# A change to a kernel

A Trainium2 kernel in raw Bass. Each change is traced through the code before it is run; then its result is given, and at the end why.

## The inputs

From the reference program:

~~~python
D_MODEL = 1024
BATCH = 1
SEQ = 256
DEPTH = 2
CHUNK = 64
N_META = 16
EPS = 1e-6
GLA_HEADS = 4
GLA_DV = D_MODEL // 2 // GLA_HEADS
GLA_DK = GLA_DV // 2
GLA_LOWRANK = 16
GLA_TAU = 16.0
FOX_DH = 64
FOX_HEADS = D_MODEL // 2 // FOX_DH
Q_BLOCK = 128
FORGET_BIAS_INIT = 4.0
D_FF = 128 * (-(-8 * D_MODEL // (3 * 128)))
CONV_W = 3
GLA_WIDTH = GLA_HEADS * GLA_DV
FOX_WIDTH = FOX_HEADS * FOX_DH
MIX_WIDTH = GLA_WIDTH + FOX_WIDTH
IN_SIZES = (GLA_HEADS * GLA_DK, GLA_HEADS * GLA_DK, GLA_WIDTH, GLA_WIDTH, GLA_LOWRANK,
            FOX_WIDTH, FOX_WIDTH, FOX_WIDTH, FOX_HEADS)
N_IN = sum(IN_SIZES)
DEPTH_2 = 1
ATTN_HEADS = 8
ATTN_KV_HEADS = 2
ATTN_HEAD_DIM = 64
Q_PER_KV = ATTN_HEADS // ATTN_KV_HEADS
WINDOW = 128
ATTN_BLOCK = WINDOW
ATTN_WIDTH = ATTN_HEADS * ATTN_HEAD_DIM
KV_WIDTH = ATTN_KV_HEADS * ATTN_HEAD_DIM
HGRN_HEADS = 4
HGRN_KEY_DIM = 128
HGRN_VAL_DIM = 128
HGRN_WIDTH = HGRN_HEADS * HGRN_VAL_DIM
HGRN_KEY_WIDTH = HGRN_HEADS * HGRN_KEY_DIM
def setup_inputs(seed=0):
    out = dict(first_inputs(seed))
    for name, value in second_inputs(seed + 1).items():
        if name != "x":
            out[name + "_2"] = value
    return out
def setup_inputs(seed=0):
    import zlib
    import numpy as np
    out = dict(_drawn_inputs(seed))
    spreads = {}
    factors = {'gla_norm': 2.797,
     'ln1_pre_2': 4.45,
     'ln1_post_2': 8.0,
     'ln2_post_2': 36.013,
     'attn_sinks_2': 21.648,
     'attn_out_norm_2': 5.398,
     'hgrn_lb_2': 8.0,
     'hgrn_out_norm_2': 8.0,
     'b_router_group_2': 3.673,
     'b_router_expert_2': 6.757}
    for name, (base, spread) in spreads.items():
        noise = np.random.default_rng([zlib.crc32(name.encode()), seed]).standard_normal(out[name].shape)
        drawn = base * np.exp(spread * noise) if base else spread * noise
        out[name] = __import__('jax').numpy.asarray(drawn.astype(out[name].dtype))
    for name, factor in factors.items():
        out[name] = (out[name] * factor).astype(out[name].dtype)
    return out
~~~

## The kernel

This version passes the check below. Parts that the changes do not touch are left out, as marked.

~~~python
from contextlib import ExitStack
import concourse.bass as bass
from concourse import mybir
F32 = mybir.dt.float32
F32R = mybir.dt.float32r
BF16 = mybir.dt.bfloat16
I32 = mybir.dt.int32
U32 = mybir.dt.uint32
ALU = mybir.AluOpType
ACT = mybir.ActivationFunctionType
AX_X = mybir.AxisListType.X
P = 128
# ... lines 13 to 29 left out
NEXP = 32
CAP = 64
OVER = 8
NPAIR = NEXP // 2
WBUF = 12
SLOTS = 2 * T2
GLA_BANK = [0, 1, 4, 5]
GLA_U = [(4, 0, 0), (4, 256, 0), (5, 0, 1), (4, 0, 2), (5, 256, 1)]
SCORE_AT = [0, META, 2 * META + P]
HG_BANK = [5, 7]
SORT_BANK = [0, 1, 2, 3, 4, 5, 7, 6]
HEADS = [0, 4, 1, 5, 2, 6, 3, 7]
CW = 256
RAW = 4
SPLIT = 2
ADA = 4
BIG = 1.0e30
IN_AT = {"gq": 0, "gk": 256, "gv": 512, "gr": 1024, "glr": 1536, "fq": 1552, "fk": 2064, "fv": 2576, "ff": 3088}
IN_ORDER = [("fk", 0), ("fq", 0), ("fv", 0), ("fk", 1), ("fq", 1), ("fv", 1),
            ("gk", 0), ("gv", 0), ("gv", 1), ("gr", 0), ("gr", 1), ("gq", 0)]
IN2_AT = {"qa": 0, "ka": 512, "qh": 768, "fh": 1280, "ih": 1792, "gh": 2304}
IN2_ORDER = [("ka", 0), ("qa", 0), ("fh", 0), ("fh", 1), ("ih", 0), ("qa", 1), ("ih", 1), ("qh", 0), ("qh", 1),
             ("gh", 0), ("gh", 1)]
UP_FROM = [0] * (DEPTH - 1) + [META - 2]
DOWN_FROM = [0] * (DEPTH - 1) + [META]
DOWN_K = [(0, 8), (8, 7), (15, 7)]
ROWS = {}
def _rows():
    at = 0
    for name, n in (("conv_w", 3 * DEPTH * 2 * FT), ("conv_b", DEPTH * 2 * FT), ("attn_norm", 16), ("ffn_norm", 16),
                    ("gla_norm", 8), ("fox_norm", 8), ("final_norm", 8), ("c", 8), ("ln1_pre", 8), ("ln1_post", 8),
                    ("ln2_pre", 8), ("ln2_post", 8), ("b_ada", 48), ("attn_out_norm", 4), ("hgrn_lb", 8),
                    ("hgrn_out_norm", 4)):
        ROWS[name] = (at, n)
        at += n
    return at
NROWS = _rows()
RBLK = -(-NROWS // P)
def gemm_groups():
    out = []
    for l in range(DEPTH):
        out += [("in", l, i) for i in range(len(IN_ORDER))]
        out += [("out", l, i) for i in range(4)]
        out += [("up", l, i) for i in range(FT)]
        out += [("down", l, i) for i in range(4)]
    out += [("in2", 0, i) for i in range(len(IN2_ORDER))]
    out += [("out2", 0, i) for i in range(4)]
    return out
GROUPS = gemm_groups()
def bank_pairs():
    pair, prev, last = {}, {}, {}
    for no, (kind, l, i) in enumerate(GROUPS):
        nth = i + {"out": 0, "up": 4, "down": 4 + FT}.get(kind, 0)
        b = 2 * (i % 2) if kind in ("in", "in2") else (2, 0, 4, 2)[i] if kind == "out2" else (2, 0, 4)[nth % 3]
        pair[kind, l, i], prev[kind, l, i] = b, last.get(b)
        last[b] = (kind, l, i)
    return pair, prev
# ... lines 87 to 93 stand in the diff
    return (f,) + PHASES[f] if 0 <= f < len(PHASES) else (None, None, None)
def y_order():
    out = []
    for p in range(len(PAIRS) + 1):
        if p:
            out.append(PAIRS[p - 1])
        f, q, kind = phase_at(p)
        if kind == "dn":
            out.append(OVERS[q])
    return out
Y_ORDER = y_order()
CHUNKS = [(g, j) for g in GROUPS for j in range(3 if g[0] == "down" else 1)]
EXPERTS_AT = len(CHUNKS)
CHUNKS += [((kind, 0, e), 0) for ab in PAIRS for kind in ("ga", "gb", "dn") for e in ab]
CHUNK_NO = {c: n for n, c in enumerate(CHUNKS)}
SLOT = [n % SPLIT for n in range(EXPERTS_AT)]
class Signal:
    def __init__(self, sem, order, known):
        self.sem, self.order, self.known = sem, order, known
    @staticmethod
    def flat(key):
        return sum((Signal.flat(k) if isinstance(k, tuple) else (k,) for k in key), ())
    def event(self, *key):
        self.order.append(self.flat(key))
        return 1
    def after(self, *key):
        return 1 if self.known is None else self.known[self.flat(key)] + 1
def build(nc, A, out, spread, known):
    orders = {}
    with ExitStack() as ctx:
        def sem(name):
            return ctx.enter_context(nc.semaphore(name))
        def signal(name):
            orders[name] = []
            numbers = None if known is None else {k: n for n, k in enumerate(known[name])}
            return Signal(sem("s_" + name), orders[name], numbers)
        top = [-(-nc.sbuf_base // 64) * 64]
        def sb(name, shape, dt=F32, at=None):
            n = 2 if dt == BF16 else 4
            for s in shape[1:]:
                n *= s
            if at is None:
                off, top[0] = top[0], top[0] + -(-n // 32) * 32
            else:
                off, at[0] = at[0], at[0] + -(-n // 32) * 32
                assert at[0] <= at[1], name
            return nc.alloc_sbuf_tensor_at(name, list(shape), dt, offset=off)
        raw = [sb(f"raw{i}", [P, 8, CW]) for i in range(RAW)]
        whi_at = top[0]
        whi = [sb(f"whi{i}", [P, 8, CW], F32R) for i in range(SPLIT)]
        wlo_at = top[0]
        wlo = [sb(f"wlo{i}", [P, 8, CW], F32R) for i in range(SPLIT)]
        ada_at = top[0]
        ada = [sb(f"ada{i}", [P, D]) for i in range(ADA)]
        m = [ada_at, ada_at + 2 * 8 * CW * 4]
        wx = [sb(f"wx{i}", [P, 8, CW], at=m) for i in range(2)]
        XT = sb("XT", [P, KT, T])
        XN_at = top[0]
        XN = sb("XN", [P, KT, T])
        xhi_at = top[0]
        xhi = sb("xhi", [P, KT, T], F32R)
        xlo_at = top[0]
        xlo = sb("xlo", [P, KT, T], F32R)
        mix_at = top[0]
        hhi, hlo = sb("hhi", [P, FT, T], F32R), sb("hlo", [P, FT, T], F32R)
        mix_end = top[0]
        sq_at = top[0]
# ... lines 161 to 166 stand in the diff
        identb, causal = sb("identb", [P, P], BF16), sb("causal", [P, P], BF16)
        same_at = top[0]
        same_c = sb("same_c", [P, P])
        restart = sb("restart", [P, T2])
        onesrow = sb("onesrow", [40, T])
        sel = sb("sel", [72, FOX_H], F32R)
# ... lines 173 to 178 stand in the diff
        wa1 = sb("wa1", [17, DEPTH, 256])
        bfo = sb("bfo", [40, DEPTH])
        wr = sb("wr", [P, KT, 36])
        rows44 = sb("rows44", [1, 44])
        bc44 = sb("bc44", [P, 44])
        epst = sb("epst", [P, 1])
        mod = sb("mod", [P, 48])
        gsc = sb("gsc", [P, 4, KT])
        cact = sb("cact", [P, KT])
        lbt = sb("lbt", [P, 4, 8])
        tok4 = sb("tok4", [P, 2, 2])
        late_at = top[0]
        adr = sb("adr", [P, D])
        pq_at = top[0]
        cv = sb("cv", [P, 2, 2, T])
        hf = sb("hf", [P, 2, T])
        keT, kdT = sb("keT", [P, HG_H, T2]), sb("kdT", [P, HG_H, T2])
        late_end = top[0]
        glr1 = sb("glr1", [17, T])
        negc = sb("negc", [72, T], F32R)
        nmx, psm, pri = sb("nmx", [P, 24]), sb("psm", [P, 24]), sb("pri", [P, 24])
        assert top[0] <= nc.sbuf_usable_end
        m = [mix_at, mix_end]
        gvt, fvt = sb("gvt", [P, 3, 512], at=m), sb("fvt", [P, 3, 512], at=m)
        ft = sb("ft", [P, 2, T], at=m)
        gqT, grT = sb("gqT", [P, 2, T], at=m), sb("grT", [P, 4, T], at=m)
        fqT, fkT = sb("fqT", [P, 4, T], at=m), sb("fkT", [P, 4, T], at=m)
        PTs, PTm = sb("PTs", [P, 2, PT_AT[2]], at=m), sb("PTm", [TAIL, 2, TAIL], at=m)
        la, kd, ST = sb("la", [P, 3, 256], at=m), sb("kd", [P, 3, 256], at=m), sb("ST", [P, 2, 5, P], at=m)
        dec = sb("dec", [P, 8], at=m)
        m = [pq_at, pq_at + 4 * 6 * T]
        Pq = sb("Pq", [P, 2, 3, T], at=m)
        m = [pq_at + 4 * 6 * T, late_end]
        part_sum = sb("part_sum", [P, 2, T], at=m)
        fz, fl = (sb(n, [40, T], at=m)[32:40, :] for n in ("fz", "fl"))
        fc = sb("fc", [72, T], at=m)[64:72, :]
        m = [mix_at, mix_end]
        xs, prm = sb("xs", [P, 3, D], at=m), sb("prm", [P, RBLK, P], at=m)
        m = [mix_at, mix_end]
        qh, fh, gh, kh = (sb(n, [P, HG_H, T2], at=m) for n in ("qh", "fh", "gh", "kh"))
        bb, ih = sb("bb", [P, HG_H, T2], at=m), sb("ih", [P, 2, 512], at=m)
        qaT, kaT, vaT = sb("qaT", [P, 4, T2], at=m), sb("kaT", [P, T2], at=m), sb("vaT", [P, T2], at=m)
        ke, At, va = sb("ke", [P, 2, HG_H, P], at=m), sb("At", [P, 2, HG_H, P], at=m), sb("va", [P, 2, P], at=m)
        P2, PT2 = sb("P2", [P, 2, 384], at=m), sb("PT2", [P, 2, 384], at=m)
        m = [ada_at, ada_at + 2 * 8 * CW * 4]
        SS = sb("SS", [P, 7, HG_H, P], at=m)
# ... lines 225 to 237 stand in the diff
        m = [sq_at, sq_at + 16 * T]
        at_rank = sb("at_rank", [P, 2, 2, 2 * P], at=m)
        m = [Xs_at, P_at]
        yl = sb("yl", [P, 2, 2, D], at=m)
        m = [late_at, late_end]
        small_at = m[0]
        htk_at = m[0]
        htk_hi, htk_lo = sb("htk_hi", [P, 2, D], F32R, at=m), sb("htk_lo", [P, 2, D], F32R, at=m)
        nbS = sb("nbS", [NEXP, P], at=m)
        found = sb("found", [P, OVER, 3], at=m)
        rp = sb("rp", [P, 2, 2, 2], at=m)
        offi = sb("offi", [P, NEXP + OVER], I32, at=m)
        wrow = sb("wrow", [P, OVER], U32, at=m)
        wrow_f, wskip = sb("wrow_f", [P, OVER], at=m), sb("wskip", [P, OVER], at=m)
        dest = sb("dest", [P, len(Y_ORDER)], U32, at=m)
        inv, skip = sb("inv", [P, len(Y_ORDER)], at=m), sb("skip", [P, len(Y_ORDER)], at=m)
        ss = sb("ss", [P, 2], at=m)
        m = [htk_at, htk_at + 16 * D]
        sg, hu = sb("sg", [P, 256], at=m), sb("hu", [P, 256], at=m)
        hut = sb("hut", [P, 2, 2, P], at=m)
        sg_o, hu_o, hut_o = sb("sg_o", [P, 256], at=m), sb("hu_o", [P, 256], at=m), sb("hut_o", [P, 2, P], at=m)
        prod_o = nc.alloc_sbuf_tensor_at("prod_o", [P, OVER, 3, 3 * NEXP], F32, offset=m[0])
        assert m[0] + 4 * OVER * 9 * NEXP <= m[1]
        wo = [sb("wo0", [P, 8 * CW], at=m)]
        def over_tile(name, like, shape, dt=F32):
            at = [like[0], like[0] + like[1]]
            return sb(name, shape, dt, at=at)
        over_whi, over_wlo = ([over_tile(f"over_{n}{i}", (at + 4 * 8 * CW * i, 4 * 8 * CW), [P, 8, CW]) for i in range(SPLIT)]
# ... lines 266 to 271 stand in the diff
        tri = over_tile("tri", (same_at, 4 * P), [P, P])
        ps = [ctx.enter_context(nc.psum_tensor(f"ps{i}", [P, 512], F32)) for i in range(8)]
        SUM = ps[7][:, 64:64 + T]
        s_raw = [sem(f"s_raw{i}") for i in range(RAW)]
        s_ada = [sem(f"s_ada{i}") for i in range(ADA)]
        s_wx = [sem(f"s_wx{i}") for i in range(6)]
# ... lines 278 to 283 stand in the diff
        s_xt = signal("xt")
        s_convolved = signal("convolved")
        s_mixout = signal("mixout")
        s_normed = signal("normed")
        s_scaled = signal("scaled")
        s_mixed = signal("mixed")
        s_scaled_n = signal("scaled_n")
        s_scaled2 = signal("scaled2")
        s_mixed2 = signal("mixed2")
        s_post = signal("post")
        s_averaged = signal("averaged")
        s_logged = signal("logged")
        s_squared = signal("squared")
        s_summed = signal("summed")
        s_w_used = signal("w_used")
        s_w_hi = signal("w_hi")
        s_x_hi = signal("x_hi")
        s_w_lo = signal("w_lo")
        s_x_lo = signal("x_lo")
        s_h_lo = signal("h_lo")
        s_filled = signal("filled")
        s_consts = signal("consts")
        s_ada_mul = signal("ada_mul")
        s_ada_used = signal("ada_used")
        s_cact = signal("cact")
        s_gated = signal("gated")
        s_params = signal("params")
        s_fz = signal("fz")
        s_fl_steps = signal("fl_steps")
        s_z = signal("z")
        s_gla_d = signal("gla_d")
        s_gla_o = signal("gla_o")
        s_nmax = signal("nmax")
        s_turned = signal("turned")
        s_pv = signal("pv")
        s_fox_o = signal("fox_o")
        s_hidden = signal("hidden")
        s_forget = signal("forget")
        s_cum = signal("cum")
        s_end_sub = signal("end_sub")
        s_hg_o = signal("hg_o")
        s_nmax2 = signal("nmax2")
        s_turned2 = signal("turned2")
        s_pv2 = signal("pv2")
        s_att_o = signal("att_o")
        s_r_sub = signal("r_sub")
        s_rooted = signal("rooted")
        s_prm_turned = signal("prm_turned")
        s_x_turned = signal("x_turned")
        s_bc = signal("bc")
        s_small_glr = signal("small_glr")
        s_lf = signal("lf")
        s_gla_e = signal("gla_e")
        s_gla_u = signal("gla_u")
        s_state = signal("state")
        s_scores = signal("scores")
# ... lines 340 to 451 left out
        def pieces(n):
            (kind, l, i), j = CHUNKS[n]
            dst = raw[n % RAW]
            if kind == "in":
                name, h = IN_ORDER[i]
                c0 = IN_AT[name] + CW * h
                return [(dst[:, :, :], kp(A["w_in"][l])[:, :, c0:c0 + CW])]
            if kind == "out":
                return [(dst[:, :, :], kp(A["w_out"][l])[:, :, CW * i:CW * (i + 1)])]
# ... lines 461 to 463 left out
            if kind == "down":
                k0, nk = DOWN_K[j]
                return [(dst[:, 0:nk, :], kp(A["w_down"][l])[:, k0:k0 + nk, CW * i:CW * (i + 1)])]
            if kind == "in2":
# ... lines 468 to 473 left out
                c0 = IN2_AT[name] + CW * h
                return [(dst[:, :, :], kp(w)[:, :, c0:c0 + CW])]
            if kind == "out2":
                cs = slice(CW * i, CW * (i + 1))
# ... lines 478 to 482 left out
        def expert_rows(kind):
            name = {"ga": "w_exp_gate_2", "gb": "w_exp_up_2", "dn": "w_exp_down_2"}[kind]
            return A[name].rearrange("l e (p j) n -> (l e p) (j n)", p=P)
        landed_at, total = [], [0] * RAW
        for n in range(EXPERTS_AT):
            total[n % RAW] += 16 * len(pieces(n))
            landed_at.append(total[n % RAW])
# ... lines 490 to 500 left out
        for name, src in row_srcs:
            at, cnt = ROWS[name]
            done = 0
            while done < cnt:
                b, r = divmod(at + done, P)
                k = min(cnt - done, P - r)
                row_dmas.append((prm[r:r + k, b, :], src[done:done + k, :]))
# ... lines 508 to 522 left out
        SMALL_ALL = 16 * len(small_dmas)
# ... lines 524 to 650 left out
        def gemm(pe, g, xkey, w, tokens=False, c0=0, order=range(8), between=None):
# ... lines 652 to 656 left out
            for j in js:
# ... lines 658 to 662 left out
                fresh = xkey is not None and g[2] == 0
# ... lines 664 to 666 left out
                if tokens:
                    tiles = [(ps[b + 1][:, 0:CW], 0), (ps[b][:, 0:CW], META), (ps[b][:, CW:2 * CW], META + P)] \
                        if w == T else [(ps[b][:, 0:CW], 0), (ps[b][:, CW:2 * CW], P)]
                    for no_, (dst, t0) in enumerate(tiles):
                        for k in range(8):
# ... lines 672 to 676 left out
                            if between is not None and (8 * no_ + k) % n_ == n_ - 1:
                                between((8 * no_ + k) // n_)
                else:
                    for at, k in enumerate(order[:nk]):
# ... lines 681 to 686 left out
                        if between is not None:
# ... lines 688 to 719 left out
        def _(sp):
# ... lines 721 to 735 left out
            for n in range(EXPERTS_AT, len(CHUNKS)):
# ... lines 737 to 739 left out
                sp.dma_start(ebuf[u], expert_rows(kind)[P * e:P * e + P, :]).then_inc(ebuf_sem[u], 16)
# ... lines 741 to 753 left out
        def _(pool):
            n_const = [0]
            def fill(t, v):
                pool.memset(t, v).then_inc(s_filled.sem, s_filled.event(n_const[0]))
                pool.wait_ge(s_filled.sem, s_filled.after(n_const[0]))
                n_const[0] += 1
            def keep(t, pattern, op, fill_, base, cm):
                pool.affine_select(out=t, in_=t, pattern=pattern, compare_op=op, fill=fill_,
# ... lines 762 to 764 left out
            fill(epst[:, :], EPS)
            fill(ident[:, :], 0.0)
            keep(ident[:, :], [[-1, P]], ALU.not_equal, 1.0, 0, 1)
            pool.memset(ones_d[:, :], 1.0 / D).then_inc(s_consts.sem, s_consts.event("ident"))
            fill(ones_1[:, :], 1.0)
            fill(ones_v[:, :], 1.0 / P)
            fill(ones_a[:, :], 1.0 / 512)
            fill(onesrow[:, :], 1.0)
            fill(glr1[:, :], 1.0)
            fill(wsm[:, :, :, 16:32], 0.0)
            fill(negc[:, :].bitcast(F32), 0.0)
            fill(sel[:, :].bitcast(F32), 0.0)
            fill(ones_f[:, :], 0.0)
            for b in range(2):
                pool_block = ones_f[64 * b:64 * b + 64, 64 * b:64 * b + 64]
                fill(pool_block, 1.0 / 64)
            fill(identb[:, :], 0.0)
            keep(identb[:, :], [[-1, P]], ALU.not_equal, 1.0, 0, 1)
            fill(causal[:, :], 0.0)
            keep(causal[:, :], [[-1, P]], ALU.is_ge, -BIG, 0, 1)
            fill(half[:, :], 0.0)
            for b in range(2):
                fill(half[64 * b:64 * b + 64, b:b + 1], 1.0)
            fill(after[:, :], 0.0)
            for b in range(2):
                blk = after[64 * b:64 * b + 64, 64 * b:64 * b + 64]
                fill(blk, 1.0)
                keep(blk, [[-1, 64]], ALU.is_gt, 0.0, 0, 1)
            pool.memset(restart[:, :], 1.0).then_inc(s_consts.sem, s_consts.event("first"))
            pool.wait_ge(s_consts.sem, s_consts.after("first"))
            for dst, src in small_dmas:
                pool.dma_start(dst, src).then_inc(s_small, 16)
            wv = kp(A["w_ada_2"][0])
            for n in range(6 * KT):
                c, k = divmod(n, KT)
                if n >= ADA:
                    pool.wait_ge(s_ada_mul.sem, s_ada_mul.after(n - ADA))
                pool.dma_start(ada[n % ADA][:, :], wv[:, k, D * c:D * c + D]).then_inc(s_ada[n % ADA], 16)
            fill(same_c[:, :], 0.0)
            for b in range(4):
                fill(same_c[32 * b:32 * b + 32, 32 * b:32 * b + 32], 1.0)
            keep(same_c[:, :], [[1, P]], ALU.is_ge, 0.0, 0, -1)
            fill(restart[:, :].rearrange("p (c t) -> p c t", t=HG_C)[:, :, 0:1], 0.0)
            fill(slope_i[:, :, :], 0.0)
            for h in range(ATT_H):
                keep(slope_i[:, h, :], [[-1, P]], ALU.not_equal, -(2.0 ** -(h + 1)), 0, 1)
            pool.iota(dist[:, :], pattern=[[-1, 2 * P]], base=P, channel_multiplier=1,
                                        allow_small_or_imprecise_dtypes=True).then_inc(s_filled.sem, s_filled.event(n_const[0]))
            pool.wait_ge(s_filled.sem, s_filled.after(n_const[0]))
            n_const[0] += 1
            keep(dist[:, :], [[-1, 2 * P]], ALU.is_ge, 2.0 ** 100, P, 1)
            keep(dist[:, :], [[1, 2 * P]], ALU.is_ge, 2.0 ** 100, -1, -1)
            pool.iota(iota32[:, :], pattern=[[1, NEXP]], base=0, channel_multiplier=0,
                                        allow_small_or_imprecise_dtypes=True).then_inc(s_filled.sem, s_filled.event(n_const[0]))
            pool.wait_ge(s_filled.sem, s_filled.after(n_const[0]))
            n_const[0] += 1
            product_done(pool, ("down", DEPTH - 1, 3))
            pool.memset(At[:, :, :, :], 0.0).then_inc(s_consts.sem, s_consts.event("second"))
            pool.wait_ge(s_a_copied.sem, s_a_copied.after(1))
            fill(tri[:, :], 1.0)
            keep(tri[:, :], [[1, P]], ALU.is_gt, 0.0, 0, -1)
            pool.wait_ge(s_scores2.sem, s_scores2.after(ATT_H - 1, 1))
            pool.iota(iota[:, :], pattern=[[1, SLOTS]], base=0, channel_multiplier=0,
                      allow_small_or_imprecise_dtypes=True).then_inc(s_filled.sem, s_filled.event(n_const[0]))
            pool.wait_ge(s_filled.sem, s_filled.after(n_const[0]))
            n_const[0] += 1
            pool.iota(tok4[:, :, :], pattern=[[P, 2], [T2, 2]], base=1, channel_multiplier=1,
                      allow_small_or_imprecise_dtypes=True).then_inc(s_filled.sem, s_filled.event(n_const[0]))
            pool.wait_ge(s_filled.sem, s_filled.after(n_const[0]))
            n_const[0] += 1
            pool.wait_ge(s_pv2.sem, s_pv2.after(ATT_H - 1))
            pool.wait_ge(s_mixed2.sem, s_mixed2.after(7))
            pool.memset(Xs[:, :, SLOTS:SLOTS + CAP], 0.0).then_inc(s_consts.sem, s_consts.event("third"))
# ... lines 838 to 850 stand in the diff
                pool.wait_ge(s_y_left.sem, s_y_left.after(y))
                pool.wait_ge(s_y_right.sem, s_y_right.after(y))
                pool.indirect_dma_start(out=spread[:, :], out_offset=bass.IndirectOffsetOnAxis(ap=dest[:, d:d + 1], axis=0),
                                        in_=Yb[:, y % 2, :], in_offset=None, bounds_check=SLOTS - 1,
                                        oob_is_err=False).then_inc(s_scat[y % 2], 16)
            pool.wait_ge(s_dest.sem, s_dest.after(0))
            for p in range(NPAIR + 1):
# ... lines 858 to 869 stand in the diff
                i = act.activation(dst, src, func, **k)
                if last:
                    i.then_inc(s_drained_act.sem, s_drained_act.event(g))
            for dst, src in row_dmas[1::2]:
                act.dma_start(dst, src).then_inc(s_prm, 16)
            for l in range(DEPTH):
                src = ("x0",) if l == 0 else ("d", 0)
                key = ("n1", l)
                if l == 0:
                    for k in range(KT):
                        act.wait_ge(s_xt.sem, s_xt.after(src, k))
                        stat_square(act, key, k, XT[:, k, :])
                        if k == 5:
                            split_hi(act, 0)
                    act.preload_act_table_set("natural_log_exp_and_others")
                stat_root(act, key)
                for k in range(KT):
                    act.wait_ge(s_normed.sem, s_normed.after(key, k))
                    x_hi(act, key, k, XN[:, k, :], T)
                if l == 0:
                    act.wait_ge(s_params.sem, s_params.after())
                    act.activation(cact[:, :], col("c", 0, 8), ACT.Silu).then_inc(s_cact.sem, s_cact.event())
                    act.preload_act_table_set("natural_log_exp_and_others")
                split_hi(act, CHUNK_NO[(("in", l, 0), 0)] + 1)
                def probabilities(s):
                    act.wait_ge(s_nmax.sem, s_nmax.after(l, s, 2))
                    if s >= 2:
                        act.wait_ge(s_turned.sem, s_turned.after(l, s - 2))
                    for q, (q0, qn) in enumerate(TOK):
                        c = s * 3 + q
                        act.activation(Pq[0:qn, s % 2, q, 0:q0 + qn], ps[4][0:qn, SCORE_AT[q]:SCORE_AT[q] + q0 + qn], ACT.Exp, bias=nmx[0:qn, c:c + 1], accum_out=psm[0:qn, c:c + 1]).then_inc(s_pexp.sem, s_pexp.event(l, s, q))
                def turned_copy(h):
                    act.wait_ge(s_turned.sem, s_turned.after(l, h))
                    if h >= 2:
                        act.wait_ge(s_pv.sem, s_pv.after(l, h - 2))
                    act.activation(PTm[:, h % 2, :], ps[5][0:TAIL, PT_AT[2]:PT_AT[2] + TAIL], ACT.Copy)
                    act.activation(PTs[:, h % 2, :], ps[5][:, 0:PT_AT[2]], ACT.Copy).then_inc(s_pt_copied.sem, s_pt_copied.event(l, h))
                def fox_square(j):
                    act.wait_ge(s_fox_o.sem, s_fox_o.after(l, j))
                    stat_square(act, ("f", l, j), 0, XN[:, 4 + j, :])
                def mix_hi(k):
                    act.wait_ge(s_mixed.sem, s_mixed.after(l, k))
                    x_hi(act, ("mix", l), k, XN[:, k, :], T)
                for i, (name, h) in enumerate(IN_ORDER):
                    g = ("in", l, i)
                    s = i - 2
                    b = pair(g)
                    full, mt = la[:, 1:3, :].rearrange("p t n -> p (t n)"), la[0:META, 0, :]
                    if name in ACT_DRAINS:
                        product_done(act, g)
                    if name in ("gv", "fv"):
                        for t in range(2):
                            o = act.activation(ft[:, t, :], ps[b + t][:, 0:T], ACT.Copy)
                        o.then_inc(s_drained_act.sem, s_drained_act.event("features", g))
                    elif name == "gr" and h == 0:
# ... lines 925 to 968 left out
                    if name in ("gv", "fv"):
                        act.wait_ge(s_turned.sem, s_turned.after("features", g))
                        t, big, small = (gvt, 1, 0) if name == "gv" else (fvt, 0, 2)
                        cs = slice(CW * h, CW * h + CW)
                        drain(g, t[:, big:big + 2, cs], ps[b][:, :].rearrange("p (t n) -> p t n", t=2), last=False)
                        drain(g, t[0:META, small, cs], ps[b + 1][0:META, 0:CW])
# ... lines 975 to 1081 left out
            for i, (name, h) in enumerate(IN2_ORDER):
# ... lines 1083 to 1097 left out
                elif name == "ih":
                    drain(g, ih[:, :, CW * h:CW * h + CW], ps[b][:, :].rearrange("p (t n) -> p t n", t=2))
# ... lines 1100 to 1160 left out
            for k in range(0, KT, 2):
                act.wait_ge(s_sorted.sem, s_sorted.after(k))
                act.activation(Xs[:, k, 0:SLOTS], ps[SORT_BANK[k]][:, :], ACT.Copy).then_inc(s_xs_even.sem, s_xs_even.event(k))
                if k == 4:
                    for t in range(2):
                        act.wait_ge(s_r_sub.sem, s_r_sub.after(t))
                        act.activation(rt[:, t, 96:104], rt[:, t, 96:104], ACT.Exp).then_inc(s_r_exp.sem, s_r_exp.event(t))
# ... lines 1168 to 1194 left out
            for p in range(NPAIR + 1):
                f, q, kind = phase_at(p)
# ... lines 1197 to 1222 left out
                if phase_at(p + 1)[2] == "ga":
                    take_over_a(phase_at(p + 1)[1])
            act.preload_act_table_set("natural_log_exp_and_others")
            for t in range(2):
                act.wait_ge(s_yl[t], 32)
                act.wait_ge(s_tail_dve.sem, s_tail_dve.after("gates"))
                act.activation(yl[:, t, 0, :], yl[:, t, 0, :], ACT.Copy, scale=rt[:, t, 107:108]).then_inc(s_tail_act.sem, s_tail_act.event("tail_a", t))
# ... lines 1230 to 1236 left out
        def _(dve):
# ... lines 1238 to 1243 left out
            for l in range(DEPTH):
# ... lines 1245 to 1294 left out
                for i, (name, h) in enumerate(IN_ORDER):
# ... lines 1296 to 1349 left out
                    if name == "gk":
# ... lines 1351 to 1353 left out
                        dve.tensor_tensor(kd[0:META, 0, :], kd[0:META, 0, :], ps[b + 1][0:META, 0:CW], ALU.mult).then_inc(s_drained_dve.sem, s_drained_dve.event(g))
# ... lines 1355 to 1635 left out
            def back_to_tokens():
# ... lines 1637 to 1639 left out
                tv = tok4[:, :, :].rearrange("p t (j o) -> p t j o", o=1).broadcast_to([P, 2, 2, NEXP])
# ... lines 1641 to 1672 left out
            R = lambda t, a, b: rt[:, t, a:b]
            r(dve.memset(rt[:, :, 0:8], -3.0e38))
# ... lines 1675 to 1678 left out
            r(dve.tensor_copy(rt[:, :, 0:4], rt[:, :, 8:12]))
# ... lines 1680 to 1685 left out
            r(dve.tensor_copy(rt[:, :, 64:65], rt[:, :, 56:57].bitcast(U32)))
# ... lines 1687 to 1689 left out
            r(dve.tensor_scalar(rt[:, :, 76:80], rt[:, :, 72:76], -1.0, BIG, ALU.add, ALU.mult))
# ... lines 1691 to 1700 left out
            r(dve.tensor_copy(rt[:, :, 64:66], rt[:, :, 56:58].bitcast(U32)))
# ... lines 1702 to 1707 left out
            dve.tensor_copy(nbS[:, :], ps[6][0:NEXP, 0:P]).then_inc(s_count_copied.sem, s_count_copied.event())
# ... lines 1709 to 1715 left out
            for t in range(2):
                ra = ps[4 + t][:, 0:2 * NEXP].rearrange("p (k e) -> p k e", k=2)
                for j in range(2):
                    o = dve.tensor_tensor(prod[:, t, j, :, :], ra, OH[:, t, j:j + 1, :].broadcast_to([P, 2, NEXP]), ALU.mult)
# ... lines 1720 to 1726 left out
            dve.tensor_copy(offi[:, 0:NEXP], ps[6][:, P:P + NEXP]).then_inc(s_offs.sem, s_offs.event(0))
            dve.tensor_copy(offn[:, :, :].rearrange("p k e -> p (k e)"), ps[6][:, P:P + 2 * NEXP]).then_inc(s_offn.sem, s_offn.event())
# ... lines 1729 to 1757 left out
            def overflow():
# ... lines 1759 to 1763 left out
                r(dve.tensor_copy(val_o[:, 2, :, :].rearrange("p s e -> p (s e)"), ps[7][:, NEXP:4 * NEXP]))
                flags = over[:, :, :].rearrange("p s e -> p (s e)")
                r(dve.tensor_tensor_scan(nth[:, :], ones_1[:, 0:3 * NEXP], flags, 0.0, ALU.mult, ALU.add))
# ... lines 1767 to 1769 left out
                for i in range(OVER):
                    o = dve.tensor_tensor(prod_o[:, i, :, :], val_o[:, :, :, :].rearrange("p v s e -> p v (s e)"),
                                          sel_o[:, i:i + 1, :].broadcast_to([P, 3, 3 * NEXP]), ALU.mult)
                r(o)
                r(dve.tensor_reduce(found[:, :, :].rearrange("p i k -> p (i k)"), prod_o[:, :, :, :].rearrange("p i k e -> p (i k) e"), AX_X, ALU.add))
                dve.tensor_copy(offi[:, NEXP:NEXP + OVER], found[:, :, 1]).then_inc(s_offs.sem, s_offs.event(1))
# ... lines 1776 to 1778 left out
                row_of(1, found[0:CAP, 0::2, 2], found[CAP:P, 1::2, 2], slice(NEXP // 2, len(Y_ORDER)))
            take_b(0)
            take_b(1)
            for p in range(NPAIR + 1):
                f, q, kind = phase_at(p)
# ... lines 1784 to 1799 left out
                if p == 0:
                    dve.wait_ge(s_moe_sums.sem, s_moe_sums.after("inverted"))
                    row_of(0, ps[7][0:CAP, 0:NEXP:2], ps[7][CAP:P, 1:NEXP:2], slice(0, NEXP // 2))
                    overflow()
                if phase_at(p + 1)[2] == "ga":
                    take_over_b(phase_at(p + 1)[1])
# ... lines 1806 to 1822 left out
        def _(pe):
# ... lines 1824 to 1840 left out
            for l in range(DEPTH):
# ... lines 1842 to 1913 left out
                def turn_features(g):
# ... lines 1915 to 1920 left out
                    for t in range(2):
                        for u in range(2):
                            c = big + P * u
                            pe.transpose(ps[b][:, CW * u + P * t:CW * u + P * t + P], ft[:, t, c:c + P], ident[:, :])
# ... lines 1925 to 1963 left out
                for i, (name, h) in enumerate(IN_ORDER):
                    gemm(pe, ("in", l, i), key, T, between=within)
                    s = i - 2
                    if i == 0:
                        if l == 0:
                            pe.wait_ge(s_small, SMALL_ALL)
# ... lines 1970 to 2179 left out
            for t in range(2):
                o = pe.matmul(ps[6][0:NEXP, 0:P], picked[:, t, :], ones_1[:, :], start=(t == 0), stop=(t == 1))
            o.then_inc(s_moe_sums.sem, s_moe_sums.event("counted"))
            for t in range(2):
                both = lambda u: picked[:, u:u + 1, :].broadcast_to([P, 2, NEXP])
                pe.matmul(ps[4 + t][:, 0:2 * NEXP], tri[:, :], both(t), start=True, stop=False)
                if t:
                    pe.matmul(ps[4 + t][:, 0:2 * NEXP], ones_1[:, :], both(0), start=False, stop=False)
            pe.wait_ge(s_count_copied.sem, s_count_copied.after())
            for t in range(2):
                pe.matmul(ps[4 + t][:, NEXP:2 * NEXP], nbS[:, :], tri[0:NEXP, 0:NEXP], start=False, stop=True)
            pe.matmul(ps[6][:, P:P + NEXP], nbS[:, :], tri[0:NEXP, 0:NEXP], start=True, stop=True)
            pe.matmul(ps[6][:, P + NEXP:P + 2 * NEXP], nbS[:, :], ident[0:NEXP, 0:NEXP], start=True, stop=True).then_inc(s_moe_sums.sem, s_moe_sums.event("ranked"))
# ... lines 2193 to 2202 left out
            def halves_wide(kind, bank, x, weights, ab, between=None):
                cs = slice(0, 256) if kind == "ga" else slice(256, 512)
                for j in range(8):
                    for half_, e in enumerate(ab):
                        mm = pe.matmul(ps[bank][CAP * half_:CAP * half_ + CAP, cs], x[:, half_, j, :],
                                       weights[half_][:, 256 * j:256 * j + 256], start=(j == 0), stop=(j == 7))
                        if j == 7:
                            mm.then_inc(s_w_used.sem, s_w_used.event(((kind, 0, e), 0)))
                    if between is not None and j == 3:
                        between()
            def halves_narrow(y, h_, weights, ab):
                for h in range(2):
                    for j in range(2):
                        for half_, e in enumerate(ab):
                            rows = slice(CAP * half_, CAP * half_ + CAP)
                            mm = pe.matmul(ps[4 + 2 * (y % 2) + h][rows, :], h_[:, j, rows],
                                           weights[half_][:, 1024 * j + 512 * h:1024 * j + 512 * h + 512],
                                           start=(j == 0), stop=(j == 1))
                            if h == 1 and j == 1:
                                mm.then_inc(s_w_used.sem, s_w_used.event((("dn", 0, e), 0)))
            def landed_weights(kind, p):
                ns = [CHUNK_NO[((kind, 0, e), 0)] for e in PAIRS[p]]
                for n in ns:
                    expert_landed(pe, n)
                return [ebuf[(n - EXPERTS_AT) % WBUF] for n in ns]
            def widen(kind, p, between=None):
                if kind == "ga":
                    pe.wait_ge(s_slot_a.sem, s_slot_a.after(p))
                    pe.wait_ge(s_slot_b.sem, s_slot_b.after(p))
                    if p >= 2:
                        pe.wait_ge(s_hu.sem, s_hu.after(p - 2))
                halves_wide(kind, p % 2, xsl[:, p % 2, :, :, :], landed_weights(kind, p), PAIRS[p], between)
            def turn(p):
                pe.wait_ge(s_hu.sem, s_hu.after(p))
                if p >= 1:
                    pe.wait_ge(s_hut_copied.sem, s_hut_copied.after(p - 1))
                for j in range(2):
                    o = pe.transpose(ps[2][:, P * j:P * j + P], hu[:, j::2], ident[:, :])
                o.then_inc(s_hut.sem, s_hut.event(p))
            def y_banks_free(y):
                if y >= 2:
                    pe.wait_ge(s_y_left.sem, s_y_left.after(y - 2))
                    pe.wait_ge(s_y_right.sem, s_y_right.after(y - 2))
                elif y == 1:
                    pe.wait_ge(s_over.sem, s_over.after())
            def narrow(p):
                y = Y_ORDER.index(PAIRS[p])
                pe.wait_ge(s_hut_copied.sem, s_hut_copied.after(p))
                y_banks_free(y)
                halves_narrow(y, hut[:, p % 2, :, :], landed_weights("dn", p), PAIRS[p])
            def turn_over(q):
                pe.wait_ge(s_hu.sem, s_hu.after("over", q))
                for j in range(2):
                    o = pe.transpose(ps[3][:, P * j:P * j + P], hu_o[:, j::2], ident[:, :])
                o.then_inc(s_hut.sem, s_hut.event("over", q))
            def phase(f, q, kind):
                if kind == "ga":
                    pe.wait_ge(s_slot_a.sem, s_slot_a.after("over", q))
# ... lines 2261 to 2268 stand in the diff
                    y_banks_free(y)
                    halves_narrow(y, hut_o[:, :, :], weights, OVERS[q])
                else:
                    halves_wide(kind, 3, xso[:, :, :, :], weights, OVERS[q])
            for p in range(NPAIR + 1):
                f, q, kind = phase_at(p)
                def turns():
                    if p:
                        turn(p - 1)
                    if kind == "dn":
                        turn_over(q)
                if p < NPAIR:
                    widen("ga", p, turns)
                else:
                    turn(p - 1)
                if p == 0:
                    pe.wait_ge(s_at_rank.sem, s_at_rank.after())
                    for s_ in range(4):
                        for t in range(2):
                            for j in range(2):
                                for half_ in range(2):
                                    o = pe.matmul(ps[7][CAP * half_:CAP * half_ + CAP, NEXP * s_:NEXP * s_ + NEXP],
                                                  at_rank[:, t, j, CAP * s_:CAP * s_ + CAP], OHv[:, t, j, :],
                                                  start=(t == 0 and j == 0), stop=(t == 1 and j == 1))
                    o.then_inc(s_moe_sums.sem, s_moe_sums.event("inverted"))
                if p >= 1:
                    narrow(p - 1)
                if p < NPAIR:
                    widen("gb", p)
                if kind is not None:
                    phase(f, q, kind)
            for t in range(2):
                for h in range(2):
                    for j in range(4):
                        o = pe.transpose(ps[2 * t + h][:, P * j:P * j + P], XT[:, 4 * h + j, META + P * t:META + P * t + P], ident[:, :])
                    o.then_inc(s_resid.sem, s_resid.event(t, h))
            pe.wait_ge(s_y_left.sem, s_y_left.after(len(Y_ORDER) - 2))
            pe.wait_ge(s_y_right.sem, s_y_right.after(len(Y_ORDER) - 2))
            for h in range(2):
                for j in range(4):
                    k = 4 * h + j
                    o = pe.matmul(ps[4 + h][:, P * j:P * j + P], gsc[:, 3, k:k + 1].broadcast_to([P, P]), ident[:, :], start=True, stop=True)
                o.then_inc(s_gain.sem, s_gain.event(h))
    return orders
_INS = ["x", "meta_tokens", "attn_norm", "w_in", "w_alpha_up", "b_alpha", "b_forget", "gla_norm", "fox_norm", "w_out",
        "ffn_norm", "w_up", "conv_w", "conv_b", "w_down", "final_norm", "c_2", "ln1_pre_2", "ln1_post_2", "ln2_pre_2",
        "ln2_post_2", "w_ada_2", "b_ada_2", "w_in_2", "attn_sinks_2", "attn_out_norm_2", "hgrn_lb_2",
        "hgrn_out_norm_2", "w_out_2", "w_router_group_2", "b_router_group_2", "w_router_expert_2", "b_router_expert_2",
        "w_exp_gate_2", "w_exp_up_2", "w_exp_down_2"]
def kernel(**inputs):
    import numpy as _np
    import concourse.bacc as _bacc
    from concourse import mybir as _mybir
    from concourse.bass_utils import run_bass_kernel_spmd as _run
    arrays = {f"in_{n}": _np.ascontiguousarray(inputs[n]) for n in _INS}
# ... lines 2324 to 2334 left out
~~~

## The check

Each version is built for the chip and then run in the instruction-level simulator with its race detector on. The run must end, and the outputs must be finite and agree with the reference within bounds. A version can fail by a data race, a semaphore race, a deadlock, NaN or inf, wrong values, a read of memory that it has not written, or a refusal by the build. The simulator fills memory that was never written with NaN and refuses most reads of bytes that still belong to an earlier tile.

## Change 1, to the kernel above

~~~diff
--- before.py
+++ after.py
@@ -87,7 +87,7 @@
 PAIR, PREV = bank_pairs()
 PAIRS = [(e, e + 1) for e in range(0, NEXP, 2)]
 OVERS = [(e, e + 1) for e in range(NEXP, NEXP + OVER, 2)]
-PHASE_FROM = 3
+PHASE_FROM = 4
 PHASES = [(q, kind) for q in range(len(OVERS)) for kind in ("ga", "gb", "dn")]
 def phase_at(p):
     f = p - PHASE_FROM
@@ -161,6 +161,7 @@
         sq = sb("sq", [P, 4, T])
         rs = sb("rs", [P, 2, T])
         ident, ones_1 = sb("ident", [P, P]), sb("ones_1", [P, P])
+        ones_at = top[0]
         ones_d, ones_v, ones_a, ones_f = (sb(n, [P, P]) for n in ("ones_d", "ones_v", "ones_a", "ones_f"))
         after = sb("after", [P, P])
         half = sb("half", [P, 2])
@@ -173,6 +174,7 @@
         slope_at = top[0]
         slope_i = sb("slope_i", [P, ATT_H, P], BF16)
         dist = sb("dist", [P, 2 * P], BF16)
+        ones_end = top[0]
         iota32 = sb("iota32", [P, NEXP])
         PC = sb("PC", [P, RBLK * P])
         wsm = sb("wsm", [P, DEPTH, KT, 40])
@@ -225,13 +227,15 @@
         m = [mix_at, mix_end]
         Xs_at = m[0]
         Xs = sb("Xs", [P, KT, SLOTS + CAP], at=m)
+        rt = sb("rt", [P, 2, 160], at=m)
+        wo_at = m[0]
         P_at = m[0]
         place = sb("place", [P, 2, SLOTS], F32R, at=m)
-        rt = sb("rt", [P, 2, 160], at=m)
         OH, OHv = sb("OH", [P, 2, 2, NEXP], at=m), sb("OHv", [P, 2, 2, NEXP], at=m)
         picked, offn = sb("picked", [P, 2, NEXP], at=m), sb("offn", [P, 2, NEXP], at=m)
         val_o, sel_o = sb("val_o", [P, 3, 3, NEXP], at=m), sb("sel_o", [P, OVER, 3 * NEXP], at=m)
         over, nth = sb("over", [P, 3, NEXP], at=m), sb("nth", [P, 3 * NEXP], at=m)
+        assert m[0] - wo_at >= 4 * 8 * CW
         wy = [sb(f"wy{i}", [P, 8, CW], at=m) for i in range(2)]
         m = [P_at, P_at + 4 * 2 * SLOTS]
         prod = sb("prod", [P, 2, 2, 2, NEXP], at=m)
@@ -266,6 +270,8 @@
                               for n, at in (("whi", whi_at), ("wlo", wlo_at)))
         xso = over_tile("xso", (sq_at, 16 * T), [P, 2, KT, CAP])
         wo.append(over_tile("wo1", (xlo_at, 4 * KT * T), [P, 8 * CW]))
+        wo.append(over_tile("wo2", (wo_at, 4 * 8 * CW), [P, 8 * CW]))
+        wo.append(over_tile("wo3", (ones_at, ones_end - ones_at), [P, 8 * CW]))
         xsl = over_tile("xsl", (xhi_at, 4 * KT * T), [P, 2, 2, KT, CAP])
         Yb = over_tile("Yb", (XN_at, 4 * KT * T), [P, 2, D])
         iota = over_tile("iota", (slope_at, 2 * ATT_H * P), [P, SLOTS])
@@ -278,6 +284,7 @@
         s_x = sem("s_x")
         s_prm = sem("s_prm")
         s_small = sem("s_small")
+        s_gather = sem("s_gather")
         s_out = sem("s_out")
         s_scat = [sem(f"s_scat{i}") for i in range(2)]
         s_yl = [sem(f"s_yl{i}") for i in range(2)]
@@ -838,13 +845,13 @@
             def load_overflow(f, q, kind):
                 if f == 0:
                     pool.wait_ge(s_over.sem, s_over.after())
-                else:
-                    q_, kind_ = PHASES[f - 1]
+                if f >= 2:
+                    q_, kind_ = PHASES[f - 2]
                     pool.wait_ge(s_w_used.sem, s_w_used.after((kind_, 0, OVERS[q_][1]), 0))
                 for half_, e in enumerate(OVERS[q]):
-                    pool.indirect_dma_start(out=wo[half_][:, :], out_offset=None, in_=expert_rows(kind),
+                    pool.indirect_dma_start(out=wo[2 * (f % 2) + half_][:, :], out_offset=None, in_=expert_rows(kind),
                                             in_offset=bass.IndirectOffsetOnAxis(ap=wrow[:, e - NEXP:e - NEXP + 1], axis=0),
-                                            bounds_check=NEXP * P - 1, oob_is_err=False).then_inc(s_small, 16)
+                                            bounds_check=NEXP * P - 1, oob_is_err=False).then_inc(s_small if f % 2 == 0 else s_gather, 16)
             def return_rows(ab):
                 y = Y_ORDER.index(ab)
                 d = ab[0] // 2
@@ -858,12 +865,12 @@
                 if p >= 1:
                     return_rows(PAIRS[p - 1])
                 f, q, kind = phase_at(p)
+                if phase_at(p + 2)[0] is not None:
+                    load_overflow(*phase_at(p + 2))
                 if kind == "dn":
                     if q == 0:
                         pool.wait_ge(s_dest.sem, s_dest.after(1))
                     return_rows(OVERS[q])
-                if phase_at(p + 1)[0] is not None:
-                    load_overflow(*phase_at(p + 1))
         @block.scalar
         def _(act):
             def drain(g, dst, src, func=ACT.Copy, last=True, **k):
@@ -2261,8 +2268,11 @@
                     pe.wait_ge(s_slot_b.sem, s_slot_b.after("over", q))
                     if q >= 1:
                         pe.wait_ge(s_hut_copied.sem, s_hut_copied.after("over", q - 1))
-                pe.wait_ge(s_small, SMALL_ALL + 32 * (f + 1))
-                weights = [w[:, :] for w in wo]
+                if f % 2 == 0:
+                    pe.wait_ge(s_small, SMALL_ALL + 32 * (f // 2 + 1))
+                else:
+                    pe.wait_ge(s_gather, 32 * (f // 2 + 1))
+                weights = [w[:, :] for w in wo[2 * (f % 2):2 * (f % 2) + 2]]
                 if kind == "dn":
                     y = Y_ORDER.index(OVERS[q])
                     pe.wait_ge(s_hut_copied.sem, s_hut_copied.after("over", q))
~~~

### Trace

1. Hunks, in order.
- `PHASE_FROM` goes from 3 to 4, so every overflow phase runs one pair later.
- `ones_at` and `ones_end` mark an SBUF range from `ones_d` to `dist`.
- `rt` moves in front of `place`. `wo_at` equals the new `P_at`, and an assert sizes the range up to `nth`.
- `wo2` lies at `wo_at`, `wo3` at `ones_at`.
- A semaphore `s_gather` is added.
- `load_overflow` waits on phase `f - 2` and fills `wo[2*(f%2)+half_]`, counting on `s_small` (even) or `s_gather` (odd).
- The Pool loop looks two phases ahead and loads before `return_rows(OVERS[q])`.
- PE picks the wait and the weights by parity.

2. Phase range. `PHASES` has 4 × 3 = 12 entries and `p` runs 0..16. With start 4, f=0 falls at p=4 and f=11 at p=15, so all phases are reached. `dn` falls at p=6, 9, 12, 15. `Y_ORDER` has 20 entries: y=0..5 are pairs 0..5, y=6 is `OVERS[0]`, y=18 is `OVERS[3]`, y=19 is pair 15. The PE tail waits for `len(Y_ORDER) - 2` = 18, which frees banks 4 and 5 for the gain matmuls; y=19 uses banks 6 and 7. That still fits.

3. Does the later last phase collide with the residual transposes in banks 0..3? Bank 3 is last written by `turn_over(3)` at p=15. PE waits for `s_hut_copied.after("over", 3)` before that phase's narrow matmuls, so the reader of bank 3 is done. Bank 2 is covered by the same wait in `narrow(15)`. No collision.

4. Space for `wo2`. Each buffer is 8·256·4 = 8192 bytes. From `wo_at`: place 4096, OH and OHv 1024, picked and offn 512, val_o 1152, sel_o 3072, over 384, nth 384, which makes 10624. The assert holds. `wo2` covers place through the first 1408 bytes of `sel_o`. The total before `wy` is unchanged, since `rt` only changed places.

5. Space for `wo3`, with T=272: four ones 2048, after 512, half 32 (8 used), identb 256, causal 256, same_c 512, restart 1024, onesrow 1088, sel 32, slope_i 2048, dist 512. The sum is 8320, at least 8192, so the assert in `sb` passes. `ident`, `ones_1` and `iota32` lie outside the range.

6. Does moving `rt` break an alias? `rt` is 2·160·4 = 1280 bytes, now at offset 18432 of the mix area, over `bb` (16384..20480) where it was over `ih`. `rt` is first written at routing, after out2, which depends on the finished HGRN output. `yl` is 16384 bytes in `[Xs_at, P_at]`, and Xs alone is 18432, so `yl` stops before `rt`. The tail's `rt[:, t, 107:108]` therefore survives, both against `yl` and against `wo2`. `prod` still shares bytes with `place`, because `P_at` moved along.

7. Who reads the bytes under `wo2` when f=1 is loaded? f=0 is loaded at p=2 after `s_over`; f=1 at p=3 has no wait of its own. Pool had already waited on `s_over` earlier on its queue. DVE reaches `overflow()` only after `s_moe_sums.after("inverted")`. PE's inverted matmuls are the last printed reader of `OHv` and follow the sort and count matmuls in PE order; the Trainium skill's TensorE page says matmuls complete in program order. `val_o`, `sel_o`, `over` and `nth` are read in `overflow`. The exact line that raises `s_over` is left out, but it must follow `found` for `wrow` to be usable by the old load. The ordering holds on what is printed.

8. The same question for `wo3`. `tri` (in same_c) is read by the rank matmuls, before the inverted ones. `iota` (in slope_i) serves building the ranks, which PE awaits through `s_at_rank`. `ones_d`, `identb`, `causal`, `restart`, `onesrow` and `dist` belong to the earlier layers. The visible tail uses `ident`, `gsc`, `rt` and `XT`. No printed late reader remains; parts of the tail are left out.

9. Semaphores. f=0, 2, 4 raise `s_small` by 32 each, and PE waits `SMALL_ALL + 32*(f//2+1)`: 32, 64, 96 extra. f=1, 3, 5 do the same on `s_gather`. f=2 is issued only after `s_w_used` of f=0's second half, which PE raises after its own wait, so increments of two phases never mix. Both DMAs of one phase are needed for the full count, in keeping with the skill's DMA page, which says only the full increment means landed.

10. Deadlock at a `dn` phase? At p=6 Pool issues `return_rows(PAIRS[5])`, then the load of f=4, waiting on `s_w_used` of f=2, which is the `dn` matmul of the same p. PE needs `y_banks_free(6)`, that is y=4 evacuated, and y=4's buffer depends on scatter y=2. Those scatters stand earlier on Pool. The gather f=2 itself was loaded at p=4. `return_rows(OVERS[0])` comes after and is not needed by that matmul. At p=15 `phase_at(17)` is None. No cycle. At p=4 the load of f=2 waits for PE's phase 0 at p=4, whose weights landed from p=2; this closes too.

11. Are all bytes of the new buffers written when a gather skips rows? `bounds_check=NEXP * P - 1, oob_is_err=False` and the name `wskip` suggest that an empty slot leaves its buffer alone. Slot 7 is always empty, since seven overflows need 455 of 512 assignments and eight need 520. `wo0` lies under `prod_o` and `wo1` under `xlo`, both fully written. `wo2` lies on full 128-partition tiles that are written. `wo3` is different: `onesrow` has 40 partitions, `sel` 72, and `half` leaves 24 bytes of padding, so some bytes were never written.

12. When would that matter? Slots fill in order through the `nth` scan. f=1 loads slot 1 into `wo3`; with at least two overflow blocks all its bytes are written at p=3, and later empty slots reuse finite weights. With fewer than two, PE would read NaN at f=1. The router's counts and the lines that form `wrow` are left out, so this depends on the data. One group feeding eight experts could hold 64 assignments per expert on average, so several overflows are possible with scaled router biases.

13. Weighing. Indices, semaphore counts, space and order all close. The riskiest access is PE's read of `wo3`, which closes if f=1's gather lands whole, awaited by `pe.wait_ge(s_gather, 32 * (f // 2 + 1))`. The remaining doubt is a skipped gather that exposes unwritten constant rows, a read of class G or E. The forecast is a pass, with that reservation.

Verdict before the run: it passes the check (chance of passing: 62 in 100).

### Result

The version produced NaN or inf.

~~~text
NonfiniteError: wo3_190 has 768 nan elements, 2.34375%
~~~

## Trying a fix

Steps 11 and 12 found it. The 768 NaN elements are 128 partitions times the six padding words behind `half`, 2.34375% of a 128 by 256 weight slice. The skipped gather for slot 1 exposes them at f=1. Zeroing all of `wo3` first also covers `onesrow`, `sel` and the huge `causal` values.

~~~diff
--- before.py
+++ after.py
@@ -846,4 +846,6 @@
                 if f == 0:
                     pool.wait_ge(s_over.sem, s_over.after())
+                if f == 1:
+                    fill(wo[3][:, :], 0.0)
                 if f >= 2:
                     q_, kind_ = PHASES[f - 2]
~~~

The fill writes every byte of `wo3` after Pool's wait on `s_over`, and `fill` waits for its own completion before the gather is issued. Skipped slots then read zeros, later ones zeros or loaded weights. The `s_filled` numbering simply continues, and no space is added. A left-out late reader of the constants could still race with the fill, and an unwritten byte under `wo2` could show next; both look unlikely. Chance of passing: 85 in 100.

The patched version passed the check.

The run bears out that unwritten bytes under `wo3` were the only fault that this check met. It was not run on a chip. The patch cures the read and keeps the change; the f=1 gathers now wait for one fill. That slot 1 is skipped rests partly on the left-out lines that form `wrow`. `wo2` still relies on old contents if its first gather is skipped; a fill there would remove that dependence.

## Why change 1 failed

The deciding rule comes from the code and the check: where a gather may skip rows, every byte of its destination that is read afterwards as floats must have been written beforehand, with finite values. Under `oob_is_err=False` a full count on `s_gather` does not show that any row was written. Before the change `wo0` lay under `prod_o`, which DVE writes fully, and `wo1` under `xlo`.

On a chip the padding would hold leftover bits; whether they harm used rows is not run and not settled by the printed lines.

The trace in hindsight. Step 11 reached the cause and step 12 named the failing case, slot 1 empty at f=1, then let "several overflows are possible" stand in for a guarantee. Step 13 repeated the condition, "closes if f=1's gather lands whole", yet forecast a pass. The wait it quotes shows that a gather finished, not that it wrote anything.

The printed code pointed the other way: `oob_is_err=False` and `wskip` provide for empty slots, and `OVER = 8` is spare capacity. The patched version does not count on how many slots fill.

Step 11's proof that slot 7 is always empty assumed one block per overflowing expert. `val_o` holds three, so an expert may need several; eight blocks still cost at least 193 + 193 + 129 = 515 assignments, above 512, so the conclusion stands.

To carry over. When a buffer filled by a gather that may skip rows is moved over other tiles, check that every byte under it, alignment padding and short-partition tiles included, was written before the first read, without counting on the gather.
